# A change to a kernel

A Trainium2 kernel in Tile for eight cores. Each change is traced through the code before it is run; then its result is given, and at the end why.

## The inputs

From the reference program:

~~~python
D_MODEL = 1024
BATCH = 1
SEQ = 1024
DEPTH = 1
SSM_D_INNER = D_MODEL
SSM_HEAD_DIM = 64
SSM_HEADS = SSM_D_INNER // SSM_HEAD_DIM
SSM_GROUPS = 4
SSM_STATE = 128
SSM_CONV = 4
SSM_CHUNK = 128
SSM_CONV_DIM = SSM_D_INNER + 2 * SSM_GROUPS * SSM_STATE
ATT_D = D_MODEL
ATT_HEAD_DIM = 64
ATT_HEADS = ATT_D // ATT_HEAD_DIM
ATT_BLOCK = 128
RMS_EPS = 1e-6
IN_SPLITS = (SSM_D_INNER, SSM_CONV_DIM, SSM_HEADS, ATT_D, ATT_D, ATT_D, ATT_HEADS, ATT_D, D_MODEL, D_MODEL)
IN_COLS = SSM_D_INNER + SSM_CONV_DIM + SSM_HEADS + 4 * ATT_D + ATT_HEADS + 2 * D_MODEL
kernel_name = 'hybrid_ssd_fox_gated_merge'
_drawn_inputs = setup_float32
def setup_float32(seed: int = 0) -> dict:
    key = jax.random.key(0)
    ks = jax.random.split(key, 16)
    f32 = jnp.float32
    nl = DEPTH
    nrm = jax.random.normal
    x = nrm(ks[0], (BATCH, SEQ, D_MODEL), f32)
    pre_norm_g = 1.0 + 0.05 * nrm(ks[1], (nl, D_MODEL), f32)
    w_in = nrm(ks[2], (nl, D_MODEL, IN_COLS), f32) * D_MODEL ** -0.5
    conv_w = nrm(ks[3], (nl, SSM_CONV, SSM_CONV_DIM), f32) * SSM_CONV ** -0.5
    conv_b = 0.02 * nrm(ks[4], (nl, SSM_CONV_DIM), f32)
    dt0 = jnp.exp(jax.random.uniform(ks[5], (nl, SSM_HEADS), f32, minval=math.log(1e-3), maxval=math.log(1e-1)))
    dt_bias = dt0 + jnp.log(-jnp.expm1(-dt0))
    a_log = jnp.log(jax.random.uniform(ks[6], (nl, SSM_HEADS), f32, minval=1.0, maxval=16.0))
    d_skip = 1.0 + 0.1 * nrm(ks[7], (nl, SSM_HEADS), f32)
    ssm_norm_g = 1.0 + 0.05 * nrm(ks[8], (nl, SSM_D_INNER), f32)
    fgate_b = jax.random.uniform(ks[9], (nl, ATT_HEADS), f32, minval=1.0, maxval=4.0)
    w_branch_ssm = nrm(ks[10], (nl, SSM_D_INNER, D_MODEL), f32) * SSM_D_INNER ** -0.5
    w_branch_att = nrm(ks[11], (nl, ATT_D, D_MODEL), f32) * ATT_D ** -0.5
    w_out = nrm(ks[12], (nl, D_MODEL, D_MODEL), f32) * D_MODEL ** -0.5
    post_norm_g = 1.0 + 0.05 * nrm(ks[13], (nl, D_MODEL), f32)
    return {'x': x, 'pre_norm_g': pre_norm_g, 'w_in': w_in, 'conv_w': conv_w, 'conv_b': conv_b,
            'dt_bias': dt_bias, 'a_log': a_log, 'd_skip': d_skip, 'ssm_norm_g': ssm_norm_g,
            'fgate_b': fgate_b, 'w_branch_ssm': w_branch_ssm, 'w_branch_att': w_branch_att,
            'w_out': w_out, 'post_norm_g': post_norm_g}
def setup_float32(seed=0):
    import zlib
    import numpy as np
    out = dict(_drawn_inputs(seed))
    spreads = {}
    factors = {'conv_b': 2.977}
    for name, (base, spread) in spreads.items():
        noise = np.random.default_rng([zlib.crc32(name.encode()), seed]).standard_normal(out[name].shape)
        drawn = base * np.exp(spread * noise) if base else spread * noise
        out[name] = __import__('jax').numpy.asarray(drawn.astype(out[name].dtype))
    for name, factor in factors.items():
        out[name] = (out[name] * factor).astype(out[name].dtype)
    return out
def setup_inputs():
    return {k: jnp.asarray(v).astype(jnp.bfloat16) for k, v in setup_float32(0).items()}
~~~

## The kernel

This version passes the check below.

~~~python
import concourse.bass as bass
import concourse.tile as tile
from concourse import mybir
F32 = mybir.dt.float32
BF = mybir.dt.bfloat16
ACT = mybir.ActivationFunctionType
ALU = mybir.AluOpType
AX = mybir.AxisListType
T = 1024
KT = 8
EPS = 1e-6
O_Z, O_XS, O_B, O_C, O_DT = 0, 1024, 2048, 2560, 3072
O_Q, O_K, O_V, O_F, O_ZA, O_GS, O_GA = 3088, 4112, 5136, 6160, 6176, 7200, 8224
def input_shard_spec():
    c8 = ("core_a", "core_b", "hbm")
    return {
        "dt_bias": (None, c8),
        "a_log": (None, c8),
        "d_skip": (None, c8),
        "fgate_b": (None, c8),
    }
def kernel(tc: tile.TileContext, ins: dict, outs: list) -> None:
    nc = tc.nc
    x, w_in, out = ins["x"], ins["w_in"], outs[0]
    pid = nc.partition_id()
    grp = pid // 2
    groups = [list(range(8))]
    with (
        tc.sbuf_pool(name="sb", bufs=1) as sb,
        tc.psum_pool(name="ps", bufs=1) as ps,
    ):
        _n = [0]
        def S(shape, dt=BF, tag=None, bufs=1):
            _n[0] += 1
            return sb.tile(shape, dt, name=f"t{_n[0]}", tag=tag or f"t{_n[0]}", bufs=bufs)
        def P1(shape=(128, 512), dt=F32):
            _n[0] += 1
            return ps.tile(list(shape), dt, name=f"p{_n[0]}", tag="b1", bufs=2)
        def PM(shape=(128, 512), dt=F32):
            _n[0] += 1
            return ps.tile(list(shape), dt, name=f"p{_n[0]}", tag="mm", bufs=2)
        def P2(shape=(128, 1024), dt=F32):
            _n[0] += 1
            return ps.tile(list(shape), dt, name=f"p{_n[0]}", tag="b2", bufs=2)
        x2 = x[0]
        win = w_in[0]
        def load_cols(eng, off, n, idx, width=None, tag=None):
            t = S([128, KT, width or n], tag=tag)
            eng.dma_start(
                out=t[:, :, 0:n],
                in_=win[:, bass.ds(idx * n + off, n)].rearrange("(k p) c -> p k c", p=128),
            )
            return t
        xb = [S([128, 1024], BF, tag=f"pk{b}", bufs=2) for b in range(8)]
        for b in range(8):
            (nc.sync if b % 2 == 0 else nc.scalar).dma_start(out=xb[b][:], in_=x2[b * 128:(b + 1) * 128, :])
        ident = S([128, 128])
        nc.vector.memset(ident[:], 0.0)
        nc.gpsimd.affine_select(out=ident[:], in_=ident[:], compare_op=ALU.not_equal, fill=1.0, base=0, pattern=[[-1, 128]], channel_multiplier=1)
        pre_g = S([128, KT], F32)
        nc.gpsimd.dma_start(out=pre_g[:], in_=ins["pre_norm_g"][0].rearrange("(k p) -> p k", p=128))
        wv = load_cols(nc.sync, O_V, 128, pid, width=132)
        nc.gpsimd.dma_start(out=wv[:, :, 128:130], in_=win[:, bass.ds(pid * 2 + O_DT, 2)].rearrange("(k p) c -> p k c", p=128))
        nc.gpsimd.dma_start(out=wv[:, :, 130:132], in_=win[:, bass.ds(pid * 2 + O_F, 2)].rearrange("(k p) c -> p k c", p=128))
        hp = S([128, 6], F32)
        for i, nm_ in enumerate(("dt_bias", "fgate_b", "a_log")):
            nc.gpsimd.dma_start(out=hp[:, 2 * i:2 * i + 2], in_=ins[nm_][0:1, :].to_broadcast([128, 2]))
        w_q = load_cols(nc.sync, O_Q, 128, pid, tag="w_q")
        w_k = load_cols(nc.sync, O_K, 128, pid, tag="w_k")
        sm16 = S([128, 16])
        for i, (off, idx) in enumerate([(0, pid), (1024, grp), (1536, grp)]):
            nc.sync.dma_start(out=sm16[:, i * 4:i * 4 + 4], in_=ins["conv_w"][0][:, bass.ds(idx * 128 + off, 128)].rearrange("j c -> c j"))
            nc.sync.dma_start(out=sm16[:, 12 + i:13 + i], in_=ins["conv_b"][0][bass.ds(idx * 128 + off, 128)].unsqueeze(1))
        for h in range(2):
            nc.sync.dma_start(out=sm16[h * 64:(h + 1) * 64, 15:16], in_=ins["d_skip"][0:1, h:h + 1].to_broadcast([64, 1]))
        w_xs = load_cols(nc.sync, O_XS, 128, pid, tag="w_xs")
        w_B = load_cols(nc.sync, O_B, 128, grp, tag="w_B")
        w_C = load_cols(nc.sync, O_C, 128, grp, tag="w_C")
        w_z = load_cols(nc.sync, O_Z, 128, pid, tag="w_z")
        w_za = load_cols(nc.sync, O_ZA, 128, pid, tag="w_za")
        tri = S([128, 128])
        nc.vector.memset(tri[:], 0.0)
        nc.gpsimd.affine_select(out=tri[:], in_=tri[:], compare_op=ALU.is_gt, fill=1.0, base=0, pattern=[[-1, 128]], channel_multiplier=1)
        mask_qk = S([128, 128])
        nc.vector.memset(mask_qk[:], 0.0)
        nc.gpsimd.affine_select(out=mask_qk[:], in_=mask_qk[:], compare_op=ALU.is_ge, fill=-1e30, base=0, pattern=[[-1, 128]], channel_multiplier=1)
        mask_kq = S([128, 128])
        nc.vector.memset(mask_kq[:], 0.0)
        nc.gpsimd.affine_select(out=mask_kq[:], in_=mask_kq[:], compare_op=ALU.is_ge, fill=-1e30, base=0, pattern=[[1, 128]], channel_multiplier=-1)
        sng = S([128, KT], F32)
        nc.gpsimd.dma_start(out=sng[:], in_=ins["ssm_norm_g"][0].rearrange("(k p) -> p k", p=128))
        pg_b = S([128, 1024])
        nc.sync.dma_start(out=pg_b[:], in_=ins["post_norm_g"][0:1, :].to_broadcast([128, 1024]))
        w_g = S([128, KT, 2048])
        for k in range(0, KT, 2):
            nc.sync.dma_start(out=w_g[:, k:k + 2, :], in_=win[k * 128:(k + 2) * 128, O_GS:O_GS + 2048].rearrange("(k p) c -> p k c", p=128))
        w_bs = S([128, KT, 1024])
        w_ba = S([128, KT, 1024])
        for t, nm_ in ((w_bs, "w_branch_ssm"), (w_ba, "w_branch_att")):
            for k in range(0, KT, 4):
                nc.sync.dma_start(out=t[:, k:k + 4, :], in_=ins[nm_][0][k * 128:(k + 4) * 128, :].rearrange("(k p) c -> p k c", p=128))
        x_own = S([128, 1024])
        nc.sync.dma_start(out=x_own[:], in_=x2[bass.ds(pid * 128, 128), :])
        nhalf = S([128, 8], F32)
        nc.vector.memset(nhalf[:], -0.5)
        warm = S([128, 1], F32)
        nc.vector.memset(warm[:], 0.0)
        nc.scalar.activation(warm[:], warm[:], ACT.Exp)
        trif = S([128, 128], F32)
        nc.vector.tensor_copy(trif[:], tri[:])
        onesf = S([128, 128], F32)
        nc.vector.memset(onesf[:], 1.0)
        ones = S([128, 128])
        nc.vector.memset(ones[:], 1.0)
        vx = S([128, 8, 2, 65])
        nc.vector.memset(vx[:, :, :, 64], 1.0)
        lfp = S([128, 8, 2], F32)
        nc.vector.memset(lfp[:, 0, :], 0.0)
        QA = [S([128, T]) for _ in range(2)]
        KA = [S([128, T]) for _ in range(2)]
        for h in range(2):
            nc.vector.memset(QA[h][64:97, :], 0.0)
            nc.vector.memset(KA[h][64:97, :], 0.0)
            nc.vector.memset(QA[h][64:67, :], 1.0)
            nc.vector.memset(KA[h][96:97, :], 1.0)
        raws = [S([128, 3 + T]) for _ in range(3)]
        for r_ in raws:
            nc.vector.memset(r_[:, 0:3], 0.0)
        ys_r = S([128, 8, 128])
        ya_r = S([128, 8, 128])
        hT = S([128, KT, T], tag="hT")
        ssx = S([128, 8], F32)
        rsx = S([128, 8], F32)
        junk_a = S([128, 1024], tag="junk")
        junk_v = S([128, 1024], tag="yt")
        for b in range(8):
            if b % 2 == 0:
                nc.scalar.activation(junk_a[:], xb[b][:], ACT.Square, accum_out=ssx[:, b:b + 1])
            else:
                nc.vector.scalar_tensor_tensor(out=junk_v[:], in0=xb[b][:], scalar=1.0, in1=xb[b][:], op0=ALU.mult, op1=ALU.mult, accum_out=ssx[:, b:b + 1])
                sl = slice(b - 1, b + 1)
                nc.vector.tensor_scalar(out=rsx[:, sl], in0=ssx[:, sl], scalar1=1024.0 * EPS, scalar2=None, op0=ALU.add)
                nc.gpsimd.tensor_tensor(out=rsx[:, sl], in0=rsx[:, sl], in1=nhalf[:, 0:2], op=ALU.pow)
                for bb in (b - 1, b):
                    nc.vector.tensor_scalar(out=xb[bb][:], in0=xb[bb][:], scalar1=rsx[:, bb:bb + 1], scalar2=32.0, op0=ALU.mult, op1=ALU.mult)
        def transposes(half):
            for k in range(KT):
                pt = (P1 if k % 2 else PM)((128, 512), BF)
                for j in range(4):
                    nc.tensor.transpose(pt[:, j * 128:(j + 1) * 128], xb[half * 4 + j][:, k * 128:(k + 1) * 128], ident[:])
                dst = hT[:, k, half * 512:(half + 1) * 512]
                if k % 2 == 0:
                    nc.scalar.activation(dst, pt[:], ACT.Copy, scale=pre_g[:, k:k + 1])
                else:
                    nc.vector.tensor_scalar(out=dst, in0=pt[:], scalar1=pre_g[:, k:k + 1], scalar2=None, op0=ALU.mult)
        def proj(w, half):
            p = PM()
            for k in range(KT):
                nc.tensor.matmul(p[:], lhsT=w[:, k, :], rhs=hT[:, k, half * 512:(half + 1) * 512], start=(k == 0), stop=(k == KT - 1))
            return p
        u = S([128, 8, 4], F32)
        for half in range(2):
            transposes(half)
            for b in range(half * 4, half * 4 + 4):
                pv = PM()
                for k in range(KT):
                    nc.tensor.matmul(pv[:, 0:132], lhsT=hT[:, k, b * 128:(b + 1) * 128], rhs=wv[:, k, :], start=(k == 0), stop=(k == KT - 1))
                nc.vector.tensor_tensor(out=u[:, b, :], in0=pv[:, 128:132], in1=hp[:, 0:4], op=ALU.add)
                nc.scalar.copy(vx[:, b, :, 0:64], pv[:, 0:128].rearrange("p (h d) -> p h d", h=2))
            sl = slice(half * 512, (half + 1) * 512)
            p = proj(w_q, half)
            nc.scalar.activation(QA[0][0:64, sl], p[0:64, :], ACT.Copy, scale=0.125)
            nc.vector.tensor_scalar(out=QA[1][0:64, sl], in0=p[64:128, :], scalar1=0.125, scalar2=None, op0=ALU.mult)
            p = proj(w_k, half)
            nc.scalar.copy(KA[0][0:64, sl], p[0:64, :])
            nc.vector.tensor_copy(KA[1][0:64, sl], p[64:128, :])
        ua = S([128, 32], F32)
        uf = u[:].rearrange("p b c -> p (b c)")
        nc.scalar.activation(ua[:], uf, ACT.Abs)
        nc.scalar.activation(ua[:], ua[:], ACT.Exp, scale=-1.0)
        nc.scalar.activation(ua[:], ua[:], ACT.Ln, bias=1.0)
        aexp = S([128, 2], F32)
        nc.scalar.activation(aexp[:], hp[:, 4:6], ACT.Exp)
        ua3 = ua[:].rearrange("p (b c) -> p b c", c=4)
        dt = S([128, 8, 2], F32)
        lf = S([128, 8, 2], F32)
        nc.vector.scalar_tensor_tensor(out=lf[:], in0=u[:, :, 2:4], scalar=0.0, in1=ua3[:, :, 2:4], op0=ALU.min, op1=ALU.subtract)
        for b in range(1, 8):
            nc.vector.tensor_tensor(out=lfp[:, b, :], in0=lfp[:, b - 1, :], in1=lf[:, b - 1, :], op=ALU.add)
        nc.vector.scalar_tensor_tensor(out=dt[:], in0=u[:, :, 0:2], scalar=0.0, in1=ua3[:, :, 0:2], op0=ALU.max, op1=ALU.add)
        da = S([128, 8, 2], F32)
        for h in range(2):
            nc.vector.tensor_scalar(out=da[:, :, h], in0=dt[:, :, h], scalar1=aexp[:, h:h + 1], scalar2=-1.0, op0=ALU.mult, op1=ALU.mult)
        def split(src, n, parts):
            res, cur = [], src
            for i in range(parts):
                hi = S([128, n])
                nc.vector.tensor_copy(hi[:], cur)
                res.append(hi)
                if i + 1 < parts:
                    nxt = S([128, n], F32)
                    nc.vector.tensor_tensor(out=nxt[:], in0=cur, in1=hi[:], op=ALU.subtract)
                    cur = nxt[:]
            return res
        pf = P1()
        nc.tensor.matmul(pf[:, 0:16], lhsT=trif[:], rhs=lf[:].rearrange("p b h -> p (b h)"), start=True, stop=False)
        nc.tensor.matmul(pf[:, 0:16], lhsT=onesf[:], rhs=lfp[:].rearrange("p b h -> p (b h)"), start=False, stop=True)
        nf = S([128, 16], F32)
        nc.vector.tensor_scalar(out=nf[:], in0=pf[:, 0:16], scalar1=-1.0, scalar2=None, op0=ALU.mult)
        n3 = split(nf[:], 16, 3)
        nfs = S([128, 2, 8, 3])
        for i in range(3):
            nc.vector.tensor_copy(nfs[:, :, :, i], n3[i][:].rearrange("p (b h) -> p h b", h=2))
        for h in range(2):
            pr = P2()
            for b in range(8):
                nc.tensor.matmul(pr[64:67, b * 128:(b + 1) * 128], lhsT=nfs[:, h, b, :], rhs=ident[:], start=True, stop=True)
            nc.scalar.copy(KA[h][64:67, :], pr[64:67, :])
        sm = S([128, 16], F32)
        nc.vector.tensor_copy(sm[:], sm16[:])
        dg = S([128, 12, 128])
        for i in range(3):
            for j in range(4):
                nc.vector.tensor_scalar(out=dg[:, i * 4 + j, :], in0=ident[:], scalar1=sm[:, i * 4 + j:i * 4 + j + 1], scalar2=None, op0=ALU.mult)
        daf = da[:].rearrange("p b h -> p (b h)")
        dtf = dt[:].rearrange("p b h -> p (b h)")
        d2 = split(daf, 16, 2)
        pcs = P1()
        for i in range(2):
            nc.tensor.matmul(pcs[:, 0:16], lhsT=tri[:], rhs=d2[i][:], start=(i == 0), stop=(i == 1))
        cs = S([128, 16], F32)
        nc.vector.tensor_copy(cs[:], pcs[:, 0:16])
        seg = S([128, 2, T], F32, tag="seg")
        ecs = S([128, 2, T])
        te = S([128, 16], F32)
        dec = S([128, 16], F32)
        for h in range(2):
            for half in range(2):
                pb = P1()
                for c4 in range(4):
                    c = half * 4 + c4
                    for i in range(2):
                        nc.tensor.matmul(pb[:, c4 * 128:(c4 + 1) * 128], lhsT=d2[i][:, c * 2 + h:c * 2 + h + 1].to_broadcast([128, 128]), rhs=tri[:], start=(i == 0), stop=(i == 1))
                nc.scalar.activation(ecs[:, h, half * 512:(half + 1) * 512], pb[:], ACT.Exp)
                for c4 in range(4):
                    c = half * 4 + c4
                    j = c * 2 + h
                    nc.vector.tensor_scalar(out=seg[:, h, c * 128:(c + 1) * 128], in0=pb[:, c4 * 128:(c4 + 1) * 128], scalar1=cs[:, j:j + 1], scalar2=0.0, op0=ALU.subtract, op1=ALU.min)
                ends = pb[:].rearrange("p (c l) -> p c l", l=128)[:, :, 127]
                cs_v = cs[:].rearrange("p (c h) -> p h c", h=2)[:, h, half * 4:(half + 1) * 4]
                nc.vector.tensor_tensor(out=te[:].rearrange("p (c h) -> p h c", h=2)[:, h, half * 4:(half + 1) * 4], in0=ends, in1=cs_v, op=ALU.subtract)
                nc.vector.tensor_copy(dec[:].rearrange("p (c h) -> p h c", h=2)[:, h, half * 4:(half + 1) * 4], ends)
        nc.scalar.activation(te[:], te[:], ACT.Exp)
        nc.scalar.activation(dec[:], dec[:], ACT.Exp)
        decay = S([128, 2, T], tag="dcy")
        for h in range(2):
            nc.scalar.activation(decay[:, h, :], seg[:, h, :], ACT.Exp)
        w2 = S([128, 16], F32)
        nc.vector.tensor_tensor(out=w2[:], in0=te[:], in1=dtf, op=ALU.mult)
        szT = S([128, T])
        szaT = S([128, T])
        nm = [S([128, 8]) for _ in range(2)]
        def maxpass(h, qb):
            p = P2()
            w = (qb + 1) * 128
            for c0 in range(0, w, 512):
                c1 = min(w, c0 + 512)
                last = c1 == w
                nc.tensor.matmul(p[:, c0:c1], lhsT=QA[h][0:67, qb * 128:(qb + 1) * 128], rhs=KA[h][0:67, c0:c1], start=True, stop=not last)
                if last:
                    nc.tensor.matmul(p[:, qb * 128:w], lhsT=ident[:], rhs=mask_qk[:], start=False, stop=True)
            nc.vector.tensor_reduce(out=nm[h][:, qb:qb + 1], in_=p[:, 0:w], op=ALU.max, axis=AX.X, negate=True)
        conv = [S([128, T]) for _ in range(3)]
        for i, w in enumerate((w_xs, w_B, w_C)):
            for half in range(2):
                p = proj(w, half)
                nc.scalar.copy(raws[i][:, 3 + half * 512:3 + (half + 1) * 512], p[:])
                if i * 2 + half < 4:
                    maxpass(0, i * 4 + half * 2)
                    maxpass(0, i * 4 + half * 2 + 1)
            for half in range(2):
                pc = P1()
                for j in range(4):
                    nc.tensor.matmul(pc[:], lhsT=dg[:, i * 4 + j, :], rhs=raws[i][:, j + half * 512:j + half * 512 + 512], start=(j == 0), stop=(j == 3))
                nc.scalar.activation(conv[i][:, half * 512:(half + 1) * 512], pc[:], ACT.Silu, bias=sm[:, 12 + i:13 + i])
        xsT, BT, CT = conv
        def maxrow(h):
            pm = P2()
            for b in range(8):
                nc.tensor.matmul(pm[96:97, b * 128:(b + 1) * 128], lhsT=nm[h][:, b:b + 1], rhs=ident[:], start=True, stop=True)
            nc.vector.tensor_copy(QA[h][96:97, :], pm[96:97, :])
        ptx = P1((128, 1024), BF)
        for c in range(8):
            nc.tensor.transpose(ptx[:, c * 128:(c + 1) * 128], xsT[:, c * 128:(c + 1) * 128], ident[:])
        xdt = S([128, 16, 64], tag="w_xs")
        xde = S([128, 16, 64], tag="w_B")
        px3 = ptx[:].rearrange("p (c f) -> p c f", f=64)
        nc.vector.tensor_tensor(out=xde[:], in0=px3, in1=w2[:].unsqueeze(2).to_broadcast([128, 16, 64]), op=ALU.mult)
        nc.vector.tensor_tensor(out=xdt[:], in0=px3, in1=dtf.unsqueeze(2).to_broadcast([128, 16, 64]), op=ALU.mult)
        ptb = P1((128, 1024), BF)
        for c in range(8):
            nc.tensor.transpose(ptb[:, c * 128:(c + 1) * 128], BT[:, c * 128:(c + 1) * 128], ident[:])
        Bt = S([128, 1024], tag="w_C")
        nc.scalar.copy(Bt[:], ptb[:])
        G, CE = decay, ecs
        cbm = S([128, T], tag="w_q")
        for half in range(2):
            pcb = P1()
            for c4 in range(4):
                c = half * 4 + c4
                nc.tensor.matmul(pcb[:, c4 * 128:(c4 + 1) * 128], lhsT=BT[:, c * 128:(c + 1) * 128], rhs=CT[:, c * 128:(c + 1) * 128], start=True, stop=True)
            nc.vector.tensor_tensor(out=cbm[:, half * 512:(half + 1) * 512].rearrange("p (c l) -> p c l", l=128), in0=pcb[:].rearrange("p (c l) -> p c l", l=128), in1=tri[:].unsqueeze(1).to_broadcast([128, 4, 128]), op=ALU.mult)
        nc.gpsimd.tensor_tensor(out=CE[:, 1, :], in0=CT[:], in1=ecs[:, 1, :], op=ALU.mult)
        nc.vector.tensor_tensor(out=CE[:, 0, :], in0=CT[:], in1=ecs[:, 0, :], op=ALU.mult)
        psts = [P1(), P1()]
        for c in range(8):
            nc.tensor.matmul(psts[c // 4][:, (c % 4) * 128:(c % 4 + 1) * 128], lhsT=Bt[:, c * 128:(c + 1) * 128], rhs=xde[:, 2 * c:2 * c + 2, :].rearrange("p a b -> p (a b)"), start=True, stop=True)
        prevf = S([128, 8, 128], F32, tag="tg")
        prevb = S([128, 8, 128], tag="w_k")
        nc.vector.tensor_copy(prevf[:, 1, :], psts[0][:, 0:128])
        for c in range(2, 8):
            for h in range(2):
                hs = slice(h * 64, (h + 1) * 64)
                j = (c - 1) * 2 + h
                nc.vector.scalar_tensor_tensor(out=prevf[:, c, hs], in0=prevf[:, c - 1, hs], scalar=dec[:, j:j + 1], in1=psts[(c - 1) // 4][:, (c - 1) % 4 * 128 + h * 64:(c - 1) % 4 * 128 + (h + 1) * 64], op0=ALU.mult, op1=ALU.add)
        nc.vector.tensor_copy(prevb[:, 1:8, :], prevf[:, 1:8, :])
        for h in range(2):
            nc.vector.tensor_tensor(out=G[:, h, :], in0=cbm[:], in1=decay[:, h, :], op=ALU.mult)
        for w, o in ((w_z, szT), (w_za, szaT)):
            for half in range(2):
                p = proj(w, half)
                nc.scalar.activation(o[:, half * 512:(half + 1) * 512], p[:], ACT.Silu)
        yT = S([128, T], tag="w_z")
        for half in range(2):
            py = P1()
            for h in range(2):
                hs = slice(h * 64, (h + 1) * 64)
                for c4 in range(4):
                    c = half * 4 + c4
                    o = py[hs, c4 * 128:(c4 + 1) * 128]
                    nc.tensor.matmul(o, lhsT=xdt[:, 2 * c + h, :], rhs=G[:, h, c * 128:(c + 1) * 128], start=True, stop=(c == 0))
                    if c > 0:
                        nc.tensor.matmul(o, lhsT=prevb[:, c, hs], rhs=CE[:, h, c * 128:(c + 1) * 128], start=False, stop=True)
            sl = slice(half * 512, (half + 1) * 512)
            yt = S([128, 512], tag="yt")
            nc.vector.scalar_tensor_tensor(out=yt[:], in0=xsT[:, sl], scalar=sm[:, 15:16], in1=py[:], op0=ALU.mult, op1=ALU.add)
            nc.vector.tensor_tensor(out=yT[:, sl], in0=yt[:], in1=szT[:, sl], op=ALU.mult)
        with tc.collective(replica_groups=groups, shared_outs=[ys_r[:], ya_r[:]], sems=2) as cc:
            cc.remote_dma_broadcast_einops(ys_r[:], yT[:], remote_sem=cc.sems[0], rearrange="R p (S t) -> S p R t")
            cc.wait_inc(cc.sems[0], 16, acquire=[ys_r[:]])
            maxrow(0)
            for qb in range(8):
                maxpass(1, qb)
            maxrow(1)
            yaT = S([128, T], tag="w_za")
            oa = S([128, 8, 128])
            for h in range(2):
                Pk = []
                po = None
                for kb in range(9):
                    if kb < 8:
                        p = P2()
                        k0 = kb * 128
                        for c0 in range(0, T, 512):
                            a, c1 = max(k0, c0), c0 + 512
                            if a >= c1:
                                continue
                            first = a == k0
                            nc.tensor.matmul(p[:, a:c1], lhsT=KA[h][0:97, k0:k0 + 128], rhs=QA[h][0:97, a:c1], start=True, stop=not first)
                            if first:
                                nc.tensor.matmul(p[:, k0:k0 + 128], lhsT=ident[:], rhs=mask_kq[:], start=False, stop=True)
                        e = S([128, T], BF, tag=f"pk{kb}", bufs=2)
                        nc.scalar.activation(e[:, k0:T], p[:, k0:T], ACT.Exp)
                        Pk.append(e)
                    qb = kb - 1
                    if qb < 0:
                        continue
                    if qb % 4 == 0:
                        po = P1((128, 4, 65))
                    for j in range(qb + 1):
                        nc.tensor.matmul(po[:, qb % 4, :], lhsT=Pk[j][:, qb * 128:(qb + 1) * 128], rhs=vx[:, j, h, :], start=(j == 0), stop=(j == qb))
                    if qb % 4 == 3:
                        rec = S([128, 4], F32, tag="rec", bufs=2)
                        nc.vector.reciprocal(rec[:], po[:, :, 64])
                        nc.vector.tensor_tensor(out=oa[:, qb - 3:qb + 1, h * 64:(h + 1) * 64], in0=po[:, :, 0:64], in1=rec[:].unsqueeze(2).to_broadcast([128, 4, 64]), op=ALU.mult)
                        if h == 1:
                            sl = slice((qb - 3) * 128, (qb + 1) * 128)
                            pt = P1((128, 512), BF)
                            for j in range(4):
                                nc.tensor.transpose(pt[:, j * 128:(j + 1) * 128], oa[:, qb - 3 + j, :], ident[:])
                            nc.vector.tensor_tensor(out=yaT[:, sl], in0=pt[:], in1=szaT[:, sl], op=ALU.mult)
            cc.remote_dma_broadcast_einops(ya_r[:], yaT[:], remote_sem=cc.sems[1], rearrange="R p (S t) -> S p R t")
            cc.wait_inc(cc.sems[1], 16, acquire=[ya_r[:]])
            w_o = []
            for k in range(KT):
                w_o.append(S([128, 1024], BF, tag=f"pk{k}", bufs=2))
                nc.sync.dma_start(out=w_o[k][:], in_=ins["w_out"][0][k * 128:(k + 1) * 128, :])
            sq = S([128, 8, 128], tag="w_B")
            nc.vector.tensor_tensor(out=sq[:], in0=ys_r[:], in1=ys_r[:], op=ALU.mult)
            pss = PM()
            for g in range(4):
                for i in range(2):
                    nc.tensor.matmul(pss[:, g:g + 1], lhsT=sq[:, 2 * g + i, :], rhs=ones[:, 0:1], start=(i == 0), stop=(i == 1))
            rg4 = S([128, 4], F32)
            nc.vector.tensor_scalar(out=rg4[:], in0=pss[:, 0:4], scalar1=1.0 / 256, scalar2=EPS, op0=ALU.mult, op1=ALU.add)
            nc.gpsimd.tensor_tensor(out=rg4[:], in0=rg4[:], in1=nhalf[:, 0:4], op=ALU.pow)
            rdg = S([128, 4, 128], tag="yt")
            for g in range(4):
                nc.vector.tensor_scalar(out=rdg[:, g, :], in0=ident[:], scalar1=rg4[:, g:g + 1], scalar2=None, op0=ALU.mult)
            rg = PM()
            for g in range(4):
                nc.tensor.matmul(rg[:, g * 128:(g + 1) * 128], lhsT=ones[:], rhs=rdg[:, g, :], start=True, stop=True)
            yn = S([128, 8, 128], tag="w_C")
            for r in range(8):
                nc.vector.scalar_tensor_tensor(out=yn[:, r, :], in0=ys_r[:, r, :], scalar=sng[:, r:r + 1], in1=rg[:, (r // 2) * 128:(r // 2 + 1) * 128], op0=ALU.mult, op1=ALU.mult)
            hown = S([128, KT, 128], tag="w_xs")
            nc.vector.tensor_copy(hown[:], hT[:, :, bass.ds(pid * 128, 128)])
            tg = S([128, 16, 128], tag="tg")
            for q in range(4):
                p = PM()
                for j in range(4):
                    m = q * 4 + j
                    for k in range(KT):
                        nc.tensor.matmul(p[:, j * 128:(j + 1) * 128], lhsT=w_g[:, k, m * 128:(m + 1) * 128], rhs=hown[:, k, :], start=(k == 0), stop=(k == KT - 1))
                nc.scalar.activation(tg[:, q * 4:(q + 1) * 4, :], p[:].rearrange("p (a b) -> p a b", b=128), ACT.Tanh, scale=0.5)
        ms = S([128, 8, 128], tag="w_q")
        mT = S([128, 8, 128], tag="w_k")
        for bi, (wb, yr) in enumerate(((w_bs, yn), (w_ba, ya_r))):
            for half in range(2):
                p = PM()
                for j in range(4):
                    m = half * 4 + j
                    for k in range(KT):
                        nc.tensor.matmul(p[:, j * 128:(j + 1) * 128], lhsT=wb[:, k, m * 128:(m + 1) * 128], rhs=yr[:, k, :], start=(k == 0), stop=(k == KT - 1))
                sl = slice(half * 4, (half + 1) * 4)
                p3 = p[:].rearrange("p (a b) -> p a b", b=128)
                dst = ms if bi == 0 else mT
                nc.vector.scalar_tensor_tensor(out=dst[:, sl, :], in0=tg[:, bi * 8 + half * 4:bi * 8 + half * 4 + 4, :], scalar=1.0, in1=p3, op0=ALU.add, op1=ALU.mult)
                if bi == 1:
                    nc.vector.tensor_tensor(out=mT[:, sl, :], in0=mT[:, sl, :], in1=ms[:, sl, :], op=ALU.add)
        po2 = []
        ss2 = S([128, 2], F32)
        for half in range(2):
            p = P1()
            for k in range(KT):
                nc.tensor.matmul(p[:], lhsT=mT[:, k, :], rhs=w_o[k][:, half * 512:(half + 1) * 512], start=(k == 0), stop=(k == KT - 1))
            nc.scalar.activation(junk_a[:, half * 512:(half + 1) * 512], p[:], ACT.Square, accum_out=ss2[:, half:half + 1])
            po2.append(p)
        nc.vector.tensor_scalar(out=pg_b[:], in0=pg_b[:], scalar1=32.0, scalar2=None, op0=ALU.mult)
        rs = S([128, 1], F32)
        nc.vector.scalar_tensor_tensor(out=rs[:], in0=ss2[:, 0:1], scalar=4096.0 * EPS, in1=ss2[:, 1:2], op0=ALU.add, op1=ALU.add)
        nc.gpsimd.tensor_tensor(out=rs[:], in0=rs[:], in1=nhalf[:, 0:1], op=ALU.pow)
        of = S([128, 1024], tag="of")
        for half in range(2):
            sl = slice(half * 512, (half + 1) * 512)
            t = S([128, 512], BF, tag="rc")
            nc.vector.scalar_tensor_tensor(out=t[:], in0=po2[half][:], scalar=rs[:, 0:1], in1=pg_b[:, sl], op0=ALU.mult, op1=ALU.mult)
            nc.vector.tensor_tensor(out=of[:, sl], in0=t[:], in1=x_own[:, sl], op=ALU.add)
        o_r = S([128, 8, 1024], tag="hT")
        with tc.collective(replica_groups=groups, shared_outs=[o_r[:]], sems=1) as cc:
            cc.remote_dma_broadcast_einops(o_r[:], of[:], remote_sem=cc.sems[0], repeat="R p f -> S p R f")
            cc.wait_inc(cc.sems[0], 16, acquire=[o_r[:]])
        nc.sync.dma_start(out=out[0].rearrange("(r p) f -> p r f", p=128), in_=o_r[:])
~~~

## The check

Each version is built for the chip and then run in the instruction-level simulator with its race detector on. The run must end, and the outputs must be finite and agree with the reference within bounds. A version can fail by a data race, a semaphore race, a deadlock, NaN or inf, wrong values, a read of memory that it has not written, or a refusal by the build. The simulator fills memory that was never written with NaN and refuses most reads of bytes that still belong to an earlier tile. Tile gives a tile its slot at its first write; tiles of one tag take their slots in the order in which the code first writes them, while other ready work may be reordered; a deadlock over slots is found when the kernel is built.

## Change 1, to the kernel above

~~~diff
--- before.py
+++ after.py
@@ -1,6 +1,8 @@
 import concourse.bass as bass
 import concourse.tile as tile
 from concourse import mybir
+from concourse.libnrt import PhysicalAddress
+from concourse.replica_groups import get_dma_mask_from_physical, logical_to_physical_core_id
 F32 = mybir.dt.float32
 BF = mybir.dt.bfloat16
 ACT = mybir.ActivationFunctionType
@@ -89,18 +91,21 @@
         nc.gpsimd.affine_select(out=mask_kq[:], in_=mask_kq[:], compare_op=ALU.is_ge, fill=-1e30, base=0, pattern=[[1, 128]], channel_multiplier=-1)
         sng = S([128, KT], F32)
         nc.gpsimd.dma_start(out=sng[:], in_=ins["ssm_norm_g"][0].rearrange("(k p) -> p k", p=128))
-        pg_b = S([128, 1024])
-        nc.sync.dma_start(out=pg_b[:], in_=ins["post_norm_g"][0:1, :].to_broadcast([128, 1024]))
+        pg_b = S([128, 512])
+        for j in range(2):
+            nc.sync.dma_start(out=pg_b[j * 64:(j + 1) * 64, :], in_=ins["post_norm_g"][0:1, j * 512:(j + 1) * 512].to_broadcast([64, 512]))
         w_g = S([128, KT, 2048])
         for k in range(0, KT, 2):
             nc.sync.dma_start(out=w_g[:, k:k + 2, :], in_=win[k * 128:(k + 2) * 128, O_GS:O_GS + 2048].rearrange("(k p) c -> p k c", p=128))
-        w_bs = S([128, KT, 1024])
+        w_bs = S([128, KT, 1024], tag="w_bs")
         w_ba = S([128, KT, 1024])
         for t, nm_ in ((w_bs, "w_branch_ssm"), (w_ba, "w_branch_att")):
             for k in range(0, KT, 4):
                 nc.sync.dma_start(out=t[:, k:k + 4, :], in_=ins[nm_][0][k * 128:(k + 4) * 128, :].rearrange("(k p) c -> p k c", p=128))
-        x_own = S([128, 1024])
-        nc.sync.dma_start(out=x_own[:], in_=x2[bass.ds(pid * 128, 128), :])
+        x_own = [S([128, 512]) for _ in range(2)]
+        for c in range(2):
+            for j in range(2):
+                nc.sync.dma_start(out=x_own[c][j * 64:(j + 1) * 64, :], in_=x2[bass.ds(pid * 64 + c * 512, 64), j * 512:(j + 1) * 512])
         nhalf = S([128, 8], F32)
         nc.vector.memset(nhalf[:], -0.5)
         warm = S([128, 1], F32)
@@ -119,15 +124,12 @@
         QA = [S([128, T]) for _ in range(2)]
         KA = [S([128, T]) for _ in range(2)]
         for h in range(2):
-            nc.vector.memset(QA[h][64:97, :], 0.0)
-            nc.vector.memset(KA[h][64:97, :], 0.0)
-            nc.vector.memset(QA[h][64:67, :], 1.0)
-            nc.vector.memset(KA[h][96:97, :], 1.0)
+            nc.gpsimd.memset(QA[h][64:67, :], 1.0)
         raws = [S([128, 3 + T]) for _ in range(3)]
         for r_ in raws:
             nc.vector.memset(r_[:, 0:3], 0.0)
         ys_r = S([128, 8, 128])
-        ya_r = S([128, 8, 128])
+        ya_r = [S([128, 8, 64]) for _ in range(2)]
         hT = S([128, KT, T], tag="hT")
         ssx = S([128, 8], F32)
         rsx = S([128, 8], F32)
@@ -208,14 +210,15 @@
         nf = S([128, 16], F32)
         nc.vector.tensor_scalar(out=nf[:], in0=pf[:, 0:16], scalar1=-1.0, scalar2=None, op0=ALU.mult)
         n3 = split(nf[:], 16, 3)
-        nfs = S([128, 2, 8, 3])
+        nfs = S([128, 2, 8, 4])
+        nc.vector.memset(nfs[:, :, :, 3], 1.0)
         for i in range(3):
             nc.vector.tensor_copy(nfs[:, :, :, i], n3[i][:].rearrange("p (b h) -> p h b", h=2))
         for h in range(2):
             pr = P2()
             for b in range(8):
-                nc.tensor.matmul(pr[64:67, b * 128:(b + 1) * 128], lhsT=nfs[:, h, b, :], rhs=ident[:], start=True, stop=True)
-            nc.scalar.copy(KA[h][64:67, :], pr[64:67, :])
+                nc.tensor.matmul(pr[64:68, b * 128:(b + 1) * 128], lhsT=nfs[:, h, b, :], rhs=ident[:], start=True, stop=True)
+            nc.scalar.copy(KA[h][64:68, :], pr[64:68, :])
         sm = S([128, 16], F32)
         nc.vector.tensor_copy(sm[:], sm16[:])
         dg = S([128, 12, 128])
@@ -259,7 +262,9 @@
         nc.vector.tensor_tensor(out=w2[:], in0=te[:], in1=dtf, op=ALU.mult)
         szT = S([128, T])
         szaT = S([128, T])
-        nm = [S([128, 8]) for _ in range(2)]
+        nm = [S([128, 8, 4]) for _ in range(2)]
+        for h in range(2):
+            nc.vector.memset(nm[h][:, :, 0:3], 1.0)
         def maxpass(h, qb):
             p = P2()
             w = (qb + 1) * 128
@@ -269,7 +274,7 @@
                 nc.tensor.matmul(p[:, c0:c1], lhsT=QA[h][0:67, qb * 128:(qb + 1) * 128], rhs=KA[h][0:67, c0:c1], start=True, stop=not last)
                 if last:
                     nc.tensor.matmul(p[:, qb * 128:w], lhsT=ident[:], rhs=mask_qk[:], start=False, stop=True)
-            nc.vector.tensor_reduce(out=nm[h][:, qb:qb + 1], in_=p[:, 0:w], op=ALU.max, axis=AX.X, negate=True)
+            nc.vector.tensor_reduce(out=nm[h][:, qb, 3:4], in_=p[:, 0:w], op=ALU.max, axis=AX.X, negate=True)
         conv = [S([128, T]) for _ in range(3)]
         for i, w in enumerate((w_xs, w_B, w_C)):
             for half in range(2):
@@ -287,8 +292,8 @@
         def maxrow(h):
             pm = P2()
             for b in range(8):
-                nc.tensor.matmul(pm[96:97, b * 128:(b + 1) * 128], lhsT=nm[h][:, b:b + 1], rhs=ident[:], start=True, stop=True)
-            nc.vector.tensor_copy(QA[h][96:97, :], pm[96:97, :])
+                nc.tensor.matmul(pm[64:68, b * 128:(b + 1) * 128], lhsT=nm[h][:, b, :], rhs=ident[:], start=True, stop=True)
+            nc.vector.tensor_copy(QA[h][64:68, :], pm[64:68, :])
         ptx = P1((128, 1024), BF)
         for c in range(8):
             nc.tensor.transpose(ptx[:, c * 128:(c + 1) * 128], xsT[:, c * 128:(c + 1) * 128], ident[:])
@@ -330,7 +335,7 @@
             for half in range(2):
                 p = proj(w, half)
                 nc.scalar.activation(o[:, half * 512:(half + 1) * 512], p[:], ACT.Silu)
-        yT = S([128, T], tag="w_z")
+        yT = S([128, 8, 2, 64], tag="w_z")
         for half in range(2):
             py = P1()
             for h in range(2):
@@ -344,53 +349,69 @@
             sl = slice(half * 512, (half + 1) * 512)
             yt = S([128, 512], tag="yt")
             nc.vector.scalar_tensor_tensor(out=yt[:], in0=xsT[:, sl], scalar=sm[:, 15:16], in1=py[:], op0=ALU.mult, op1=ALU.add)
-            nc.vector.tensor_tensor(out=yT[:, sl], in0=yt[:], in1=szT[:, sl], op=ALU.mult)
-        with tc.collective(replica_groups=groups, shared_outs=[ys_r[:], ya_r[:]], sems=2) as cc:
-            cc.remote_dma_broadcast_einops(ys_r[:], yT[:], remote_sem=cc.sems[0], rearrange="R p (S t) -> S p R t")
+            nc.vector.tensor_tensor(out=yT[:, :, half, :], in0=yt[:].rearrange("p (s t) -> p s t", t=64), in1=szT[:, sl].rearrange("p (s t) -> p s t", t=64), op=ALU.mult)
+        with tc.collective(replica_groups=groups, shared_outs=[ys_r[:], ya_r[0][:], ya_r[1][:]], sems=3) as cc:
+            cc.remote_dma_broadcast_einops(ys_r[:], yT[:].rearrange("p s c t -> p (s c t)"), remote_sem=cc.sems[0], rearrange="R p (S t) -> S p R t")
             cc.wait_inc(cc.sems[0], 16, acquire=[ys_r[:]])
             maxrow(0)
             for qb in range(8):
                 maxpass(1, qb)
             maxrow(1)
-            yaT = S([128, T], tag="w_za")
             oa = S([128, 8, 128])
-            for h in range(2):
-                Pk = []
-                po = None
-                for kb in range(9):
-                    if kb < 8:
-                        p = P2()
-                        k0 = kb * 128
-                        for c0 in range(0, T, 512):
-                            a, c1 = max(k0, c0), c0 + 512
-                            if a >= c1:
-                                continue
-                            first = a == k0
-                            nc.tensor.matmul(p[:, a:c1], lhsT=KA[h][0:97, k0:k0 + 128], rhs=QA[h][0:97, a:c1], start=True, stop=not first)
-                            if first:
-                                nc.tensor.matmul(p[:, k0:k0 + 128], lhsT=ident[:], rhs=mask_kq[:], start=False, stop=True)
-                        e = S([128, T], BF, tag=f"pk{kb}", bufs=2)
-                        nc.scalar.activation(e[:, k0:T], p[:, k0:T], ACT.Exp)
-                        Pk.append(e)
-                    qb = kb - 1
-                    if qb < 0:
-                        continue
-                    if qb % 4 == 0:
-                        po = P1((128, 4, 65))
-                    for j in range(qb + 1):
-                        nc.tensor.matmul(po[:, qb % 4, :], lhsT=Pk[j][:, qb * 128:(qb + 1) * 128], rhs=vx[:, j, h, :], start=(j == 0), stop=(j == qb))
-                    if qb % 4 == 3:
-                        rec = S([128, 4], F32, tag="rec", bufs=2)
-                        nc.vector.reciprocal(rec[:], po[:, :, 64])
-                        nc.vector.tensor_tensor(out=oa[:, qb - 3:qb + 1, h * 64:(h + 1) * 64], in0=po[:, :, 0:64], in1=rec[:].unsqueeze(2).to_broadcast([128, 4, 64]), op=ALU.mult)
-                        if h == 1:
-                            sl = slice((qb - 3) * 128, (qb + 1) * 128)
-                            pt = P1((128, 512), BF)
-                            for j in range(4):
-                                nc.tensor.transpose(pt[:, j * 128:(j + 1) * 128], oa[:, qb - 3 + j, :], ident[:])
-                            nc.vector.tensor_tensor(out=yaT[:, sl], in0=pt[:], in1=szaT[:, sl], op=ALU.mult)
-            cc.remote_dma_broadcast_einops(ya_r[:], yaT[:], remote_sem=cc.sems[1], rearrange="R p (S t) -> S p R t")
-            cc.wait_inc(cc.sems[1], 16, acquire=[ya_r[:]])
+            yaT = [S([128, 512], tag=f"ya{c}") for c in range(2)]
+            Pk = {}
+            def scores(c, h, pr):
+                p = P2()
+                e0 = max(0, pr * 256 - c * 512)
+                for i in range(2):
+                    kb = 2 * pr + i
+                    nc.tensor.matmul(p[:, i * 512 + e0:(i + 1) * 512], lhsT=KA[h][0:68, kb * 128:(kb + 1) * 128], rhs=QA[h][0:68, c * 512 + e0:(c + 1) * 512], start=True, stop=(kb < 4 * c))
+                    if kb >= 4 * c:
+                        d = i * 512 + kb * 128 - c * 512
+                        nc.tensor.matmul(p[:, d:d + 128], lhsT=ident[:], rhs=mask_kq[:], start=False, stop=True)
+                tag = pr + 2 * h if c == 0 else (pr + 4 * (1 - h))
+                e = S([128, 1024], BF, tag=f"pk{tag}", bufs=2)
+                nc.scalar.activation(e[:, e0:], p[:, e0:], ACT.Exp)
+                Pk[c, h, pr] = e
+            pos = {}
+            def pv(c, h, qbs):
+                if (c, h) not in pos:
+                    pos[c, h] = P1((128, 4, 65))
+                po = pos[c, h]
+                for qb in qbs:
+                    for kb in range(qb + 1):
+                        o = (kb % 2) * 512 + (qb - 4 * c) * 128
+                        nc.tensor.matmul(po[:, qb % 4, :], lhsT=Pk[c, h, kb // 2][:, o:o + 128], rhs=vx[:, kb, h, :], start=(kb == 0), stop=(kb == qb))
+                if qbs[-1] % 4 < 3:
+                    return
+                rec = S([128, 4], F32, tag="rec", bufs=2)
+                nc.vector.reciprocal(rec[:], po[:, :, 64])
+                nc.vector.tensor_tensor(out=oa[:, 4 * c:4 * c + 4, h * 64:(h + 1) * 64], in0=po[:, :, 0:64], in1=rec[:].unsqueeze(2).to_broadcast([128, 4, 64]), op=ALU.mult)
+                if h == 1:
+                    pt = P1((128, 512), BF)
+                    for j in range(4):
+                        nc.tensor.transpose(pt[:, j * 128:(j + 1) * 128], oa[:, 4 * c + j, :], ident[:])
+                    nc.vector.tensor_tensor(out=yaT[c][:], in0=pt[:], in1=szaT[:, c * 512:(c + 1) * 512], op=ALU.mult)
+                    cc.remote_dma_broadcast_einops(ya_r[c][:], yaT[c][:], remote_sem=cc.sems[1 + c], rearrange="R p (S t) -> S p R t")
+                    cc.wait_inc(cc.sems[1 + c], 16, acquire=[ya_r[c][:]])
+            work = []
+            for c in range(2):
+                for h in range(2):
+                    for pr in range(2 * c + 2):
+                        work.append((scores, (c, h, pr)))
+                        if pr >= 2 * c:
+                            work.append((pv, (c, h, [2 * pr, 2 * pr + 1])))
+            late = []
+            for fn, args in work:
+                if fn is scores:
+                    fn(*args)
+                    for a in late:
+                        pv(*a)
+                    late = []
+                else:
+                    late.append(args)
+            for a in late:
+                pv(*a)
             w_o = []
             for k in range(KT):
                 w_o.append(S([128, 1024], BF, tag=f"pk{k}", bufs=2))
@@ -414,7 +435,8 @@
             for r in range(8):
                 nc.vector.scalar_tensor_tensor(out=yn[:, r, :], in0=ys_r[:, r, :], scalar=sng[:, r:r + 1], in1=rg[:, (r // 2) * 128:(r // 2 + 1) * 128], op0=ALU.mult, op1=ALU.mult)
             hown = S([128, KT, 128], tag="w_xs")
-            nc.vector.tensor_copy(hown[:], hT[:, :, bass.ds(pid * 128, 128)])
+            for c in range(2):
+                nc.vector.tensor_copy(hown[:, :, c * 64:(c + 1) * 64], hT[:, :, bass.ds(pid * 64 + c * 512, 64)])
             tg = S([128, 16, 128], tag="tg")
             for q in range(4):
                 p = PM()
@@ -423,41 +445,59 @@
                     for k in range(KT):
                         nc.tensor.matmul(p[:, j * 128:(j + 1) * 128], lhsT=w_g[:, k, m * 128:(m + 1) * 128], rhs=hown[:, k, :], start=(k == 0), stop=(k == KT - 1))
                 nc.scalar.activation(tg[:, q * 4:(q + 1) * 4, :], p[:].rearrange("p (a b) -> p a b", b=128), ACT.Tanh, scale=0.5)
-        ms = S([128, 8, 128], tag="w_q")
-        mT = S([128, 8, 128], tag="w_k")
-        for bi, (wb, yr) in enumerate(((w_bs, yn), (w_ba, ya_r))):
+            ms = S([128, 8, 128], tag="w_q")
             for half in range(2):
                 p = PM()
                 for j in range(4):
                     m = half * 4 + j
                     for k in range(KT):
-                        nc.tensor.matmul(p[:, j * 128:(j + 1) * 128], lhsT=wb[:, k, m * 128:(m + 1) * 128], rhs=yr[:, k, :], start=(k == 0), stop=(k == KT - 1))
+                        nc.tensor.matmul(p[:, j * 128:(j + 1) * 128], lhsT=w_bs[:, k, m * 128:(m + 1) * 128], rhs=yn[:, k, :], start=(k == 0), stop=(k == KT - 1))
                 sl = slice(half * 4, (half + 1) * 4)
-                p3 = p[:].rearrange("p (a b) -> p a b", b=128)
-                dst = ms if bi == 0 else mT
-                nc.vector.scalar_tensor_tensor(out=dst[:, sl, :], in0=tg[:, bi * 8 + half * 4:bi * 8 + half * 4 + 4, :], scalar=1.0, in1=p3, op0=ALU.add, op1=ALU.mult)
-                if bi == 1:
-                    nc.vector.tensor_tensor(out=mT[:, sl, :], in0=mT[:, sl, :], in1=ms[:, sl, :], op=ALU.add)
-        po2 = []
-        ss2 = S([128, 2], F32)
-        for half in range(2):
-            p = P1()
+                nc.vector.scalar_tensor_tensor(out=ms[:, sl, :], in0=tg[:, sl, :], scalar=1.0, in1=p[:].rearrange("p (a b) -> p a b", b=128), op0=ALU.add, op1=ALU.mult)
+            nc.vector.tensor_scalar(out=pg_b[:], in0=pg_b[:], scalar1=32.0, scalar2=None, op0=ALU.mult)
+        of = [S([128, 512], tag=f"of{c}") for c in range(2)]
+        def finish(c):
+            mT = S([128, 8, 64], tag=f"mT{c}")
+            ts = slice(c * 64, (c + 1) * 64)
+            for half in range(2):
+                p = PM((128, 4, 64))
+                for j in range(4):
+                    m = half * 4 + j
+                    for k in range(KT):
+                        nc.tensor.matmul(p[:, j, :], lhsT=w_ba[:, k, m * 128:(m + 1) * 128], rhs=ya_r[c][:, k, :], start=(k == 0), stop=(k == KT - 1))
+                sl = slice(half * 4, (half + 1) * 4)
+                nc.vector.scalar_tensor_tensor(out=mT[:, sl, :], in0=tg[:, 8 + half * 4:12 + half * 4, ts], scalar=1.0, in1=p[:], op0=ALU.add, op1=ALU.mult)
+                nc.vector.tensor_tensor(out=mT[:, sl, :], in0=mT[:, sl, :], in1=ms[:, sl, ts], op=ALU.add)
+            po = P1()
             for k in range(KT):
-                nc.tensor.matmul(p[:], lhsT=mT[:, k, :], rhs=w_o[k][:, half * 512:(half + 1) * 512], start=(k == 0), stop=(k == KT - 1))
-            nc.scalar.activation(junk_a[:, half * 512:(half + 1) * 512], p[:], ACT.Square, accum_out=ss2[:, half:half + 1])
-            po2.append(p)
-        nc.vector.tensor_scalar(out=pg_b[:], in0=pg_b[:], scalar1=32.0, scalar2=None, op0=ALU.mult)
-        rs = S([128, 1], F32)
-        nc.vector.scalar_tensor_tensor(out=rs[:], in0=ss2[:, 0:1], scalar=4096.0 * EPS, in1=ss2[:, 1:2], op0=ALU.add, op1=ALU.add)
-        nc.gpsimd.tensor_tensor(out=rs[:], in0=rs[:], in1=nhalf[:, 0:1], op=ALU.pow)
-        of = S([128, 1024], tag="of")
-        for half in range(2):
-            sl = slice(half * 512, (half + 1) * 512)
+                for j in range(2):
+                    nc.tensor.matmul(po[j * 64:(j + 1) * 64, :], lhsT=mT[:, k, :], rhs=w_o[k][:, j * 512:(j + 1) * 512], start=(k == 0), stop=(k == KT - 1))
+            ss = S([128, 2], F32)
+            rs = S([128, 1], F32)
+            nc.scalar.activation(junk_a[:, 0:512], po[:], ACT.Square, accum_out=ss[:, 0:1])
+            for j in range(2):
+                nc.vector.tensor_copy(ss[j * 64:(j + 1) * 64, 1:2], ss[(1 - j) * 64:(2 - j) * 64, 0:1])
+            nc.vector.scalar_tensor_tensor(out=rs[:], in0=ss[:, 0:1], scalar=4096.0 * EPS, in1=ss[:, 1:2], op0=ALU.add, op1=ALU.add)
+            nc.gpsimd.tensor_tensor(out=rs[:], in0=rs[:], in1=nhalf[:, 0:1], op=ALU.pow)
             t = S([128, 512], BF, tag="rc")
-            nc.vector.scalar_tensor_tensor(out=t[:], in0=po2[half][:], scalar=rs[:, 0:1], in1=pg_b[:, sl], op0=ALU.mult, op1=ALU.mult)
-            nc.vector.tensor_tensor(out=of[:, sl], in0=t[:], in1=x_own[:, sl], op=ALU.add)
-        o_r = S([128, 8, 1024], tag="hT")
-        with tc.collective(replica_groups=groups, shared_outs=[o_r[:]], sems=1) as cc:
-            cc.remote_dma_broadcast_einops(o_r[:], of[:], remote_sem=cc.sems[0], repeat="R p f -> S p R f")
-            cc.wait_inc(cc.sems[0], 16, acquire=[o_r[:]])
-        nc.sync.dma_start(out=out[0].rearrange("(r p) f -> p r f", p=128), in_=o_r[:])
+            nc.vector.scalar_tensor_tensor(out=t[:], in0=po[:], scalar=rs[:, 0:1], in1=pg_b[:], op0=ALU.mult, op1=ALU.mult)
+            nc.vector.tensor_tensor(out=of[c][:], in0=t[:], in1=x_own[c][:], op=ALU.add)
+        o_r = [S([128, 8, 512], tag=tag) for tag in ("hT", "w_bs")]
+        with tc.collective(replica_groups=groups, shared_outs=[o_r[0][:], o_r[1][:]], sems=2) as cc:
+            for c in range(2):
+                finish(c)
+                o2 = out[0][c * 512:(c + 1) * 512, :].rearrange("(r t) f -> t r f", t=64)
+                for arm in tc.SwitchCoreId([mybir.EngineType.Pool, mybir.EngineType.SP]):
+                    rank = arm.logical % 8
+                    phys = logical_to_physical_core_id(arm.logical - rank, arm.node_id_4)
+                    dst = PhysicalAddress.from_phys(phys, node_id=arm.node_id_4)
+                    mask = get_dma_mask_from_physical(arm.pa.phys, phys)
+                    cc.remote_dma(o_r[c][:, rank, :], of[c][:], remote_sem=cc.sems[c], pid=dst.pnc, routing_id=dst.rid, dma_engine_mask=mask)
+                    if rank == 0:
+                        arrivals = sum(
+                            bin(get_dma_mask_from_physical(logical_to_physical_core_id(arm.logical + r, arm.node_id_4), phys)).count("1")
+                            for r in range(8)
+                        )
+                        cc.wait_inc(cc.sems[c], arrivals, acquire=[o_r[c][:]])
+                        for j in range(2):
+                            nc.sync.dma_start(out=o2[:, :, j * 512:(j + 1) * 512], in_=o_r[c][j * 64:(j + 1) * 64, :, :])
~~~

### Trace

1. Hunks in order.
 - Imports: `PhysicalAddress`, `get_dma_mask_from_physical`, `logical_to_physical_core_id`.
 - `pg_b` becomes [128,512], its two column halves on partitions 0-63 and 64-127.
 - `w_bs` gets a tag; `x_own` becomes two [128,512] tiles.
 - `QA`/`KA`: four memsets become one gpsimd memset of `QA[h][64:67, :]`.
 - `ya_r` becomes two [128,8,64] tiles.
 - `nfs` and `nm` get a last dim of 4; helper rows move from 96 to 67; `pr` and `pm` use partitions 64:68.
 - `yT` becomes [128,8,2,64], each core owning two 64-token runs.
 - The first collective has 3 semaphores; the attention is rewritten as `scores`/`pv` over chunks of 512 queries, tags `pk0`..`pk7`, `rec`, `ya0`, `ya1`.
 - `hown` is copied in two pieces; `ms` moves inside the collective; the tail becomes `finish(c)`.
 - The last collective uses per-arm `remote_dma` to rank 0 and two output DMAs per chunk.

2. Helper rows: is row 67 written before it is read? For `KA`, `nc.vector.memset(nfs[:, :, :, 3], 1.0)` makes the fourth stationary column ones. The product with `ident` puts 1.0 on partition 67, and `nc.scalar.copy(KA[h][64:68, :], pr[64:68, :])` stores it. For `QA`, columns 0:3 of `nm` are ones and column 3 is the negated maximum, so `nc.vector.tensor_copy(QA[h][64:68, :], pm[64:68, :])` writes ones on 64-66 and the maximum on 67. Of `QA`, `maxpass` reads only 0:67, which the gpsimd memset and the projection copies cover. The dropped rows 67-96 are no longer read, since the new matmul uses `0:68`. Output start partition 64 with M=4 lies in one quadrant. The helper rows are complete.

3. `nm` slices: `maxpass(0, 0..7)` runs in the conv loop (i=0 gives 0,1,2,3; i=1 gives 4..7), and `maxpass(1, qb)` runs for all eight before `maxrow(1)`. All `nm[h][:, :, 3]` are therefore written, and 0:3 come from the memset.

4. `yT`: for half 0, `yt` viewed as 8 runs of 64 goes to `yT[:, s, 0, :]`, and half 1 to `yT[:, s, 1, :]`. Core s then receives tokens 64s..64s+63 and 512+64s..575+64s. `hown` takes `pid * 64 + c * 512`, and `x_own` the same rows. The layouts agree.

5. `scores`, first trip c=0, h=0, pr=0: `e0 = max(0, 0) = 0`. i=0 writes p columns 0:512, i=1 writes 512:1024, each one bank. Masks go to d=0 and d=512+128=640. The exp reads `p[:, 0:]`, all 1024 columns, all written.

6. Block kb=1 against queries 0-127 (columns 512:640) is unmasked though non-causal. Can it overflow the exponential? Forget sums make it grow with distance up to 255 positions; at roughly 0.3 to 0.4 per position it could come near the fp32 limit for a head with a small `fgate_b`. `pv` for qb=0 reads kb=0 only, so no output takes those values. An infinity there depends on the drawn values and cannot be settled from the lines.

7. Next trip, c=0, h=0, pr=1: `e0 = max(0, 256 - 0) = 256`. The matmuls are `p[:, i * 512 + e0:(i + 1) * 512]`: i=0 writes 256:512, i=1 writes 768:1024. The masks lie inside: kb=2 gives d=256, kb=3 gives d=512+384=896. Written columns: 256:512 and 768:1024. Then `nc.scalar.activation(e[:, e0:], p[:, e0:], ACT.Exp)` reads 256:1024. Columns 512:768 of this tile are read; does any line write them? The tile `p = P2()` is fresh for the call, and the only writers are the two matmuls and the two mask matmuls just listed. None touches 512:768.

8. What lies there? `P2` has two slots shared by tag `b2`. The earlier users of the tag are the `pr` tiles, `maxpass`, `maxrow` and the pr=0 `scores` tile. `maxpass(1, 7)` wrote all 1024 columns of one slot, and the pr=0 tile all 1024 of another. The bytes at 512:768 (the first half of the second bank) still belong to an earlier tile. By the check, such a read is refused. `first_mm` does not help: the Trainium skill (PSUM) says it clears written bits over the bank, not data, and unwritten bytes keep their old contents.

9. Does the result's disuse excuse it? `pv` for kb=3, qb=3 reads o=512+384=896, and for kb=2 reads 256 or 384, so the stale exponentials at 512:768 are never consumed. Output values would be right, yet the ScalarE read itself happens. The removed code read `p[:, k0:T]`, exactly what its matmuls had written; the pairing of two key blocks opened the hole.

10. Recurrence: c=0, h=1, pr=1 and c=1, pr=3 (768-512=256) for both heads repeat it. c=1, pr 0..2 have e0=0 and are whole.

11. `pk` slots: pk0 carries the `xb` tile, then e(0,0,0), e(1,1,0) and `w_o[0]`, with two slots. e(1,1,0) replaces `xb`, read long before; `w_o[0]` replaces e(0,0,0), whose last `pv` precedes. No cycle. `P1`: one `po` per (c,h) plus `pt`, released in order, within two slots.

12. `finish`: `po[j * 64:(j + 1) * 64, :]` opens two groups in one bank but in quadrants 0-1 and 2-3. The skill's PSUM page calls groups in different quadrants independent. `ss` column 1 is filled by crosswise copies before `rs` reads it. `o_r[1]` takes the `w_bs` slot after the `ms` matmuls. All eight cores' arrivals at rank 0 are summed from masks over r=0..7; the helper bodies are not printed, so nothing more is concluded there.

13. Weighing: the only certain fault is the exp read of unwritten PSUM columns 512:768, met at the second `scores` call on every core and every schedule. An overflow in step 6 is merely possible and unused by the output. The forecast is a refusal of a read of bytes still belonging to an earlier tile, at `e0` = 256.

Verdict before the run: it reads memory that it has not written, or goes out of bounds (chance of passing: 4 in 100).

### Result

The version read memory that it had not written, or went out of bounds.

~~~text
concourse.bass_interp.WorkerFailure: Worker process crashed during simulation: 1 (exit code 1), 2 (exit code 1), 3 (exit code 1), 4 (exit code 1), 5 (exit code 1), 6 (exit code 1), 7 (exit code 1), 8 (exit code 1)
Worker 1 raised RuntimeError: Attempt to read data for psum tensor p177_1005 (id: 80) accessed memory that's potentially conflicting with
- p169_975 (line 46, id: 76)
- p171_985 (line 46, id: 78)
~~~

## Trying a fix

Step 7 found this fault. Line 46 returns `P2` tiles: p177 is the second `scores` tile; the old owners p169 and p171 are `maxpass(1, 6)` and `maxrow(1)`. Each exponential must read only written columns; starting each diagonal block at its own first query also spares step 6's block.

~~~diff
--- before.py
+++ after.py
@@ -372,5 +372,6 @@
                 tag = pr + 2 * h if c == 0 else (pr + 4 * (1 - h))
                 e = S([128, 1024], BF, tag=f"pk{tag}", bufs=2)
-                nc.scalar.activation(e[:, e0:], p[:, e0:], ACT.Exp)
+                for lo, hi in ([(e0, 512), (e0 + 640, 1024)] if pr >= 2 * c else [(0, 1024)]):
+                    nc.scalar.activation(e[:, lo:hi], p[:, lo:hi], ACT.Exp)
                 Pk[c, h, pr] = e
             pos = {}
~~~

For `e0` = 256 the exponentials read 256:512 and 896:1024, all written; for `e0` = 0 they read 0:512 and 640:1024. `pv` takes column 128 * (qb - 4c) of a block only for qb at least kb, so every column it reads is stored. Pairs before the diagonal stay one instruction. No tile or slot is added. The main risk is a hidden fault in the per-arm `remote_dma` tail and its arrival count, which this crash came before. Chance of passing: 77 in 100.

The patched version passed the check.

The run confirms that the refused read is gone and that nothing later fails the check; the patched version was not run on a chip. The patch cures the fault and gives up the single exponential per diagonal pair. Starting the odd block 128 columns later was not tested alone, so its need is not shown. Letting the score matmuls also write 512:768 was another place. The forecast's "For `e0` = 0" holds for diagonal pairs; c=1 with pr 0 or 1 reads 0:1024.

## Why change 1 failed

The rule comes from the check: most reads of bytes that still belong to an earlier tile are refused, even where the result is unused. Before the change each tile held one key block, and the exp's `p[:, k0:T]` was one unbroken range that its matmuls had written. With two blocks in a tile, the columns skipped at the head of the odd block lie in the middle of `p[:, e0:]`.

On a chip only the checker objects, as the code shows: `pv` reads only columns from each block's own query onward, so the stale exponentials in 512:768 are never used. Not run.

The trace in hindsight. The forecast was right, and step 7 decided it. Step 8 named the right tag, but not the tiles that own the bytes.

Step 8 is false where it puts `maxpass(1, 7)` in one slot and the pr=0 tile in another. `maxpass(1, 7)` and the pr=0 tile used the same slot, one after the other; the refused tile took the slot of `maxpass(1, 6)` and `maxrow(1)`.

Step 2 is false by one row: row 67 is still read by `0:68`, and only rows 68-96 are no longer read. Row 67 is written, so the step's finding holds.

The result bears out step 9: a read is refused even where its result is unused. Step 6's overflow doubt stays open for the failing version's later blocks, since its run stops at the second `scores` call; the patched version never exponentiates those columns. Step 12 left the arrival helpers unseen; the patched version passed with that tail unchanged.

To carry over. When several matmul blocks are packed into one PSUM tile and each skips its first columns, check that whatever evacuates them skips the unwritten columns in every block, not only in the first.
